# A change to a kernel

A Trainium2 kernel in raw Bass. Each change is traced through the code before it is run; then its result is given, and at the end why.

## The inputs

From the reference program:

~~~python
D_MODEL = 1024
BATCH = 1
SEQ = 256
DEPTH = 2
GRID_W = 64
CTX_LEN = 256
EPS = 1e-6
F_FLOOR = 1e-20
N_MOD = 6
HG_WIDTH = 512
HG_HEADS = 4
HG_DIM = HG_WIDTH // HG_HEADS
CHUNK = 16
SC_WIDTH = 512
SC_HALF = SC_WIDTH // 2
CONV_W = 3
IN_COLS = 5 * HG_WIDTH + 3 * SC_WIDTH
SPLITS = tuple(HG_WIDTH * i for i in range(1, 6)) + (5 * HG_WIDTH + SC_WIDTH, 5 * HG_WIDTH + 2 * SC_WIDTH)
PEER_HEADS = 8
PEER_QDIM = 256
PEER_HALF = PEER_QDIM // 2
N_KEYS = 128
N_EXPERTS = N_KEYS * N_KEYS
PEER_TOPK = 16
PEER_BLOCK = 128
DEPTH_2 = 4
N_MIXERS = 3
N_META = 16
NORM_EPS = 1e-6
FOX_HEADS = 16
FOX_HEAD_DIM = D_MODEL // FOX_HEADS
FOX_Q_BLOCK = 128
FOX_IN = 4 * D_MODEL + FOX_HEADS
GLA_HEADS = 4
GLA_DK = D_MODEL // 2 // GLA_HEADS
GLA_DV = D_MODEL // GLA_HEADS
GLA_GATE_RANK = 16
GLA_GATE_NORMALIZER = 16.0
GLA_CHUNK = 64
GLA_QK = GLA_HEADS * GLA_DK
GLA_V = GLA_HEADS * GLA_DV
GLA_IN = 2 * GLA_QK + 2 * GLA_V + GLA_GATE_RANK
GDN_HEADS = 8
GDN_DK = 128
GDN_DV = 128
def setup_inputs(seed=0):
    out = dict(first_inputs(seed))
    for name, value in second_inputs(seed + 1).items():
        if name != "x":
            out[name + "_2"] = value
    return out
def setup_inputs(seed=0):
    import zlib
    import numpy as np
    out = dict(_drawn_inputs(seed))
    spreads = {}
    factors = {'ctx': 2.673,
     'c_ctx': 3.692,
     'fox_q_gain_2': 8.0,
     'fox_k_gain_2': 8.0,
     'gla_o_gain_2': 4.93,
     'gdn_o_gain_2': 7.38}
    for name, (base, spread) in spreads.items():
        noise = np.random.default_rng([zlib.crc32(name.encode()), seed]).standard_normal(out[name].shape)
        drawn = base * np.exp(spread * noise) if base else spread * noise
        out[name] = __import__('jax').numpy.asarray(drawn.astype(out[name].dtype))
    for name, factor in factors.items():
        out[name] = (out[name] * factor).astype(out[name].dtype)
    return out
~~~

## The kernel

This version passes the check below. Parts that the changes do not touch are left out, as marked.

~~~python
import numpy as np
from collections import namedtuple
from contextlib import ExitStack, contextmanager
import concourse.bass as bass
from concourse import mybir
from concourse.alu_op_type import AluOpType as ALU
F32 = mybir.dt.float32
F32R = mybir.dt.float32r
I32 = mybir.dt.int32
U32 = mybir.dt.uint32
ACT = mybir.ActivationFunctionType
AX = mybir.AxisListType.X
# ... lines 13 to 16 left out
SEQ = 256
# ... lines 18 to 33 left out
KF = D_FF // P
# ... lines 35 to 59 left out
def constants():
# ... lines 61 to 70 left out
    put("pick2", sum((i[:, None] == np.arange(FOX_HEADS)[None, :] + r) for r in (0, 32, 64, 96)))
# ... lines 72 to 82 left out
    both[:, LEVELS - 1] += both[:, LEVELS]
    put("fwd", fwd.reshape(P, -1))
    put("iota", np.arange(TOPK)[None, :])
    return c, both.reshape(P, -1)
class Program:
# ... lines 88 to 99 stand in the diff
    if old:
        k.nc.clear_and_free_semaphores(old)
    else:
        k.nc.all_engine_barrier()
def sbuf(k, es, name, shape, dtype=F32):
# ... lines 105 to 118 left out
def plan_weights(a):
    units = []
    def chunks(w, order):
        for c in order:
            units.append((w[c], w.shape[-1]))
    for l in range(DEPTH):
        chunks(a.w_in[l], (*range(4, 12), *range(4), *range(12, 32)))
        if l == 0:
            for m in range(MOD_FIRST, DEPTH * 48):
                units.append((a.w_mod[m // 48][m % 48], D))
        chunks(a.w_out[l], range(8))
        chunks(a.peer_wq[l], range(16))
    for i in range(4):
# ... lines 132 to 140 left out
        for c in range(KD):
            for k0 in range(0, KF, KD):
                n = min(KD, KF - k0) * P
                units.append((a.w_down_2[i][c][:, k0 * P:k0 * P + n], n))
    return units
def load_unit(k, sp, u):
    if u < len(k.units):
        src, n = k.units[u]
        sp.dma_start(k.ring[:, u % RING, 0:n], src).then_inc(k.landed[u % RING], 16)
class Norm:
    signals = "squares added sum logged root scaled shifted"
    def __init__(self, k, x, T, gain, shift, out, scaled=False):
        self.k, self.x, self.T, self.gain, self.shift, self.out, self.scaled = k, x, T, gain, shift, out, scaled
# ... lines 154 to 159 left out
    def done(self, s):
        return s.scaled if self.shift is None else s.shifted
    def act_square(self, act, s, c):
        act.activation(self.sq[:, c, :], self.x[:, c, :], ACT.Square).then_inc(s.squares, 1)
# ... lines 164 to 166 left out
    def act_root(self, act, s):
        act.wait_ge(s.sum, 1)
        act.activation(self.rstd[:, :], self.bank, ACT.Ln, scale=1.0 / D, bias=self.k.eps[:, 0:1]).then_inc(s.logged, 1)
        act.wait_ge(s.logged, 1)
        act.activation(self.rstd[:, :], self.rstd[:, :], ACT.Exp, scale=-0.5).then_inc(s.root, 1)
    def act_shift(self, act, s, c):
        if self.shift is not None:
            if not self.scaled:
                act.wait_ge(s.scaled, c + 1)
# ... lines 176 to 178 left out
            last.then_inc(s.shifted, 1)
    def pe_sum(self, pe, s):
        pe.wait_ge(s.added, KD - 1)
        pe.matmul(self.bank, self.k.ones, self.total[:, :], start=True, stop=True).then_inc(s.sum, 1)
    def dve_add(self, dve, s):
        for c in range(1, KD):
            dve.wait_ge(s.squares, c + 1)
            if c > 1:
                dve.wait_ge(s.added, c - 1)
            dve.tensor_tensor(self.total[:, :], self.sq[:, 0, :] if c == 1 else self.total[:, :], self.sq[:, c, :],
                              ALU.add).then_inc(s.added, 1)
    def dve_scale(self, dve, s, c):
        if c == 0:
            dve.wait_ge(s.root, 1)
        if self.shift is not None:
# ... lines 194 to 198 left out
        last.then_inc(s.scaled, 1)
def rms_norm(k, name, x, T, gain, out, sp_side):
    norm = Norm(k, x, T, gain, None, out)
    with ExitStack() as es, stage(k, name, norm.signals + " loaded") as (block, s):
# ... lines 203 to 220 left out
class Steps:
# ... lines 222 to 224 left out
    def run(self, evicted):
        for _ in range(2):
            if self.need is not None and self.need <= evicted:
                self.need = next(self.program, None)
    def finish(self):
        while self.need is not None:
# ... lines 231 to 237 left out
def stream(k, name, outs, x, evict, signals="", gain=None, norm=None, split_x=None, ahead=True, tables=False,
           pe_side=nothing, act_side=nothing, dve_side=nothing, tail=3, pool_side=None, sp_side=None, sp_end=None):
    first, n_units = k.used, sum(o[0] for o in outs)
    k.used += n_units
    k.done += n_units
    made_from, k.made = k.made, min(len(k.units), k.used + (SPLIT - 1 if ahead else 0))
# ... lines 244 to 246 left out
    KT, T = x.shape[1], x.shape[2]
# ... lines 248 to 253 left out
    for u in range(n_units):
        here = []
        while gone < len(outs) and last_unit[gone] <= u and len(here) < 2 and (gain is None or u >= LAG):
            here.append(gone)
            gone += 1
        evictions.append(here)
        evicted.append(gone)
    evictions[-1] += range(gone, len(outs))
# ... lines 262 to 268 stand in the diff
            high, low = split_x
        if gain is not None:
            sq = k.H[:, :, 0:T]
            total = sbuf(k, es, "total", [P, T])
            total_bank = k.bank[SIDE_BANKS[1]][:, 0:T]
        rooted = norm is not None and not norm.scaled
        together = 3 if norm is not None else 1
# ... lines 276 to 278 left out
        def _(sp):
            if sp_side is not None:
# ... lines 281 to 284 left out
            if sp_end is not None:
                sp_end(sp, s)
        if pool_side is not None:
            @block.gpsimd
            def _(pool):
                pool_side(pool, s)
        @block.tensor
        def _(pe):
# ... lines 293 to 297 left out
            elif norm is not None:
                fill(k, pe, 10, 0)
            elif split_x is None:
                fill(k, pe, 4, 0)
            for u, (c, j) in enumerate(unit_of):
# ... lines 303 to 309 left out
                if u == 0 and together > 1:
                    for v in range(1, together):
                        pe.wait_ge(k.low_made, count(first + v))
                    for t in range(KD):
                        pe.wait_ge(s.x_low, t + 1)
                        ends = []
                        for v in range(together):
                            slot = (first + v) % SPLIT
                            for n_pass, (w, xx) in enumerate(((k.w_high, high), (k.w_high, low), (k.w_low, high))):
# ... lines 319 to 324 left out
                for i in range(min(KD, KT - j * KD)):
                    t = j * KD + i
                    if u == 0 and split_x is None:
                        pe.wait_ge(s.x_low, t + 1)
                    cols = slice(i * m, (i + 1) * m)
                    for n_pass, (w, xx) in enumerate(((k.w_high, high), (k.w_high, low), (k.w_low, high))):
# ... lines 331 to 333 left out
                if gain is not None and u == 2:
                    pe.wait_ge(s.added, KD - 1)
                    pe.matmul(total_bank, k.ones, total[:, :], start=True, stop=True).then_inc(s.sum, 1)
                if u == LAG:
                    if gain is not None or rooted:
                        pe.wait_ge(s.logged, 1)
# ... lines 340 to 342 left out
            if steps is not None:
# ... lines 344 to 474 left out
        rows = sbuf(k, es, "rows", [P, 2, 4 * P])
# ... lines 476 to 575 left out
class Modulation:
# ... lines 577 to 586 left out
        self.rows = sbuf(self.k, es, "rows", [P, 3 * P])
# ... lines 588 to 600 left out
    def turned(self, half):
# ... lines 602 to 644 left out
        for l, which in ((0, 1), (1, 0), (1, 1)):
# ... lines 646 to 650 left out
class HgrnSide:
    signals = "turned side_took sig gated fed logs order summed"
    def __init__(self, k, l, values, z, sums, low, gate):
        self.k, self.l, self.values, self.z, self.sums, self.low, self.gate = k, l, values, z, sums, low, gate
# ... lines 655 to 664 left out
    def act(self, act, s):
        k, l, z, sums, low = self.k, self.l, self.z, self.sums, self.low
        def gates(n):
            upper, lower = k.upper[:, l, n:n + 1], k.lower[:, l, n:n + 1]
# ... lines 669 to 678 left out
        def turned(c):
# ... lines 680 to 706 left out
    def dve(self, dve, s):
        k, sums, low = self.k, self.sums, self.low
        order = Order(dve, s.order)
# ... lines 710 to 741 left out
def hgrn_attention(k, q, key, bc, att, mod=None):
# ... lines 743 to 752 left out
    with ExitStack() as es, stage(k, "attend", "logged keyed minused neighbours apart decayed scaled scored copied took") as (block, s):
# ... lines 754 to 778 left out
        def _(act):
# ... lines 780 to 804 left out
            act.activation(grow(1), grow(1), ACT.Exp).then_inc(s.decayed, 1)
# ... lines 806 to 810 left out
            last.then_inc(s.decayed, 1)
# ... lines 812 to 821 left out
            last.then_inc(s.decayed, 1)
# ... lines 823 to 825 left out
        def _(dve):
            def factors(n):
                m = levels[n]
                if n >= 3:
                    dve.wait_ge(s.scored, n - 1)
                dve.wait_ge(s.decayed, n)
                dve.tensor_tensor(qh[:, n % 2, :, :], q, grow(m), ALU.mult).then_inc(s.scaled, 1)
            def take(m):
                dve.wait_ge(s.scored, at[m] + 1)
# ... lines 835 to 840 left out
            def differences(m):
# ... lines 842 to 845 left out
                last.then_inc(s.apart, 1)
# ... lines 847 to 853 left out
            dve.tensor_tensor(kh(0), key[:, 0, :, :], key[:, 1, :, :], ALU.add).then_inc(s.scaled, 1)
            dve.wait_ge(s.logged, 1)
# ... lines 856 to 862 left out
            for n in range(2, NS):
                factors(n)
                if levels[n - 1] == 2:
                    dve.wait_ge(s.copied, 1)
# ... lines 867 to 872 left out
        def _(pe):
            for n, m in enumerate(levels):
                pe.wait_ge(s.scaled, n + 1)
                if m in copied_before:
                    pe.wait_ge(s.copied, copied_before[m])
# ... lines 878 to 890 left out
                        else:
                            last = pe.matmul(bank[:, h * P:(h + 1) * P], keys, queries[:, t * P:(t + 1) * P], start=True, stop=True)
                last.then_inc(s.scored, 1)
                if mod:
                    mod.pe_group(pe, share[n])
# ... lines 896 to 902 stand in the diff
        sq = sbuf(k, es, "sq", [P, HG_HEADS * SEQ])
        rstd = sbuf(k, es, "rstd", [P, HG_HEADS * SEQ])
        if mod:
            @block.sync
            def _(sp):
                mod.sp(sp, share)
        @block.gpsimd
        def _(pool):
            if from_state:
                conv.run(pool, s)
            conv.give(pool, s, from_state)
        @block.vector
        def _(dve):
            order = Order(dve, s.order)
            if from_state:
                for d in range(2):
                    dve.wait_ge(s.grown, d + 1)
                    dve.tensor_tensor(grow[:, d, :, :], grow[:, d, :, :], q, ALU.mult).then_inc(s.fed, 1)
            dve.wait_ge(s.root, 1)
# ... lines 922 to 929 left out
        def _(act):
            if from_state:
                act.activation(grow[:, 0, :, :], bc[:, 0, :, :], ACT.Exp).then_inc(s.grown, 1)
                for h in range(HG_HEADS):
                    last = act.activation(grow[:, 1, h, :], bc[:, 1, h, :], ACT.Exp, bias=k.back_total[:, h:h + 1])
                last.then_inc(s.grown, 1)
            act.wait_ge(s.mixed, 1)
            for h in range(HG_HEADS):
                last = act.activation(sq[:, SEQ * h:SEQ * (h + 1)], k.bank[h][:, 0:SEQ], ACT.Square)
            last.then_inc(s.squares, 1)
            act.wait_ge(s.sums, 1)
            for n in range(2):
                last = act.activation(rstd[:, 512 * n:512 * (n + 1)], k.bank[4 + n][:, :], ACT.Ln, scale=1.0 / P, bias=k.eps[:, 0:1])
            last.then_inc(s.logged, 1)
            act.wait_ge(s.logged, 1)
            act.activation(rstd[:, :], rstd[:, :], ACT.Exp, scale=-0.5).then_inc(s.root, 1)
# ... lines 946 to 948 left out
        def _(pe):
# ... lines 950 to 956 left out
            if from_state:
                fill(k, pe, 4, BANKS - 3)
                for d in range(2):
                    pe.wait_ge(s.fed, d + 1)
                    for h in range(HG_HEADS):
                        last = mix(k.state[:, d, h, :], grow[:, d, h, :], h, False, d == 1)
            last.then_inc(s.mixed, 1)
            for g in late:
                mod.pe_group(pe, g)
            pe.wait_ge(s.squares, 1)
            for n in range(2):
                last = pe.matmul(k.bank[4 + n][:, :], k.ones, sq[:, 512 * n:512 * (n + 1)], start=True, stop=True)
            last.then_inc(s.sums, 1)
            if mod:
                mod.pe_turn(pe, 1 if from_state else 0)
            pe.wait_ge(s.logged, 1)
            fill(k, pe, 15, BANKS - 3)
# ... lines 974 to 980 stand in the diff
            @block.gpsimd
            def _(pool):
                conv.run(pool, s)
        @block.scalar
        def _(act):
            for h in range(HG_HEADS):
                act.activation(dec[:, 0, h, :], bc[:, 0, h, :], ACT.Exp, scale=-1.0, bias=bc[:, 0, h, SEQ - 1:SEQ])
            act.activation(dec[:, 1, :, :], bc[:, 1, :, :], ACT.Exp, scale=-1.0).then_inc(s.grown, 1)
# ... lines 989 to 993 left out
        def _(dve):
            dve.wait_ge(s.grown, 1)
            dve.tensor_tensor(dec[:, :, :, :], dec[:, :, :, :], key[:, :, :, :], ALU.mult).then_inc(s.fed, 1)
            for n in range(4):
                dve.wait_ge(s.turned, n + 1)
                dve.tensor_copy(turned[:, n // 2, n % 2, :, :],
                                k.bank[n][:, :].rearrange("p (h d) -> p h d", h=HG_HEADS)).then_inc(s.took, 1)
            dve.wait_ge(s.summed, 1)
# ... lines 1002 to 1004 left out
        def _(pe):
# ... lines 1006 to 1009 left out
            pe.wait_ge(s.fed, 1)
            for n in range(4):
# ... lines 1012 to 1014 left out
                last.then_inc(s.turned, 1)
# ... lines 1016 to 1018 left out
            for d in range(2):
                for h in range(HG_HEADS):
                    for i in range(2):
                        last = pe.matmul(k.bank[4 + d][:, h * P:(h + 1) * P], turned[:, i, d, h, :],
                                         k.v[:, s0 // P + i, h * P:(h + 1) * P], start=(i == 0), stop=(i == 1))
            last.then_inc(s.summed, 1)
class ShortConv:
# ... lines 1026 to 1031 left out
    def run(self, pool, s):
        u, y, product = self.u, self.y, self.product
        order = Order(pool, s.conv)
# ... lines 1035 to 1050 left out
    def give(self, pool, s, from_state):
        if from_state:
            pool.wait_ge(s.grown, 2)
# ... lines 1054 to 1063 left out
def token_mixer_1(k, l, norm):
    with ExitStack() as es:
        proj = sbuf(k, es, "proj", [P, 28, TWO])
        H = k.H
# ... lines 1068 to 1081 left out
        for n, s0 in enumerate((0, SEQ)):
# ... lines 1083 to 1085 left out
            with ExitStack() as inner:
# ... lines 1087 to 1091 left out
                conv = ShortConv(k, l, n == 1, part(16), part(20), part(24), H[:, 4:8, s0:s0 + SEQ])
# ... lines 1093 to 1112 left out
        self.lowest = sbuf(k, es, "lowest", [P, 4])
# ... lines 1114 to 1191 left out
def peer(k, a, l, tiles, norm):
    H = k.H
    with ExitStack() as es:
# ... lines 1195 to 1197 left out
        with ExitStack() as inner:
# ... lines 1199 to 1218 left out
            stream(k, "peer_wq", [(1, P, 0, T)] * (2 * PEER_HEADS), H[:, :, T0:T0 + T],
                   lambda dve, c, bank, s: dve.tensor_copy(qr[:, c, :], bank[:, 0:T]), norm=norm, ahead=False,
                   signals="keys scored scores step spread chosen", pe_side=pe_side, act_side=act_side, dve_side=dve_side, sp_side=sp_side)
        hT = sbuf(k, es, "hT", [P, len(tiles), D])
        peer_experts(k, a, l, tiles, qr, hT, choice)
def peer_experts(k, a, l, tiles, qr, hT, choice):
# ... lines 1225 to 1230 left out
    with ExitStack() as es, stage(k, "experts", slots + " hturned hrows scored took step chosen spread grown weights dotted "
                                  "gelu weighed diag summed out_rows turned added") as (block, s):
        landed = [s.landed0, s.landed1, s.landed2, s.landed3, s.landed4, s.landed5, s.landed6, s.landed7]
        rows = sbuf(k, es, "rows", [P, SLOTS - 2, 2 * D])
# ... lines 1235 to 1243 left out
        keys, scores, expert, top, lowest = choice.keys, choice.scores, choice.expert, choice.top, choice.lowest
# ... lines 1245 to 1416 left out
def project_residual_2(k, name, x, n_units=1, split_x=None, t0=0, out=None):
    T = T2 - t0
# ... lines 1419 to 1445 left out
def head_norms(k, name, sets, ones, width, mean=True, gated=None):
    chunks = [(x, c) for x, _ in sets for c in range(KD)]
    with ExitStack() as es, stage(k, name, "squares summed logged root normed") as (block, s):
# ... lines 1449 to 1472 left out
        def _(dve):
            for n in range(0, len(chunks), 2):
                dve.wait_ge(s.root, n // 2 + 1)
                x, c = chunks[n]
                dve.scalar_tensor_tensor(out=x[:, c:c + 2, :], in0=x[:, c:c + 2, :], scalar=sets[n // KD][1], in1=rstd[:, n:n + 2, :],
                                         op0=ALU.mult, op1=ALU.mult).then_inc(s.normed, 1)
            if gated is not None:
                out, gate = gated
                dve.wait_ge(s.normed, len(chunks) // 2)
                dve.tensor_tensor(out, sets[0][0], gate, ALU.mult)
def fox(k, a, j, gain):
    H = k.H
    with ExitStack() as es:
# ... lines 1486 to 1490 left out
        with ExitStack() as inner:
# ... lines 1492 to 1496 left out
            normed = [(q[:, c, :], k.qgain[:, 0:1]) for c in range(KD)] + [(kk[:, c, :], gk) for c in range(KD)]
            NN = len(normed)
            side_bank = lambda n: k.bank[SIDE_BANKS[n % 2]][:, 0:T2]
            turn_pe, turn_act = turn_values(k, values, v, 1 + NN, NN)
            def evict(dve, c, bank, s, root):
                if c == 0:
                    return dve.tensor_tensor(f[:, 0, :], bank[0:FOX_HEADS, 0:T2], root[0:FOX_HEADS, :], ALU.mult)
                c -= 1
                return dve.tensor_tensor((q, kk, values, gate)[c // KD][:, c % KD, :], bank[:, 0:T2], root[:, :], ALU.mult)
# ... lines 1506 to 1513 left out
            def act_side(act, s):
# ... lines 1515 to 1520 left out
                for n in range(NN + 3):
                    yield n + 2
                    if n < NN:
# ... lines 1524 to 1526 left out
                        act.activation(sq[:, n % 3, :], normed[n][0], ACT.Square).then_inc(s.head_squares, 1)
                    if 2 <= n < NN + 2:
                        act.wait_ge(s.head_summed, n - 1)
                        if n >= 6:
                            act.wait_ge(s.normed, n - 5)
# ... lines 1532 to 1541 left out
            def dve_side(dve, s):
# ... lines 1543 to 1553 left out
                for n in range(NN):
                    yield n + 7
                    dve.wait_ge(s.head_root, n + 1)
                    part, g = normed[n]
                    dve.scalar_tensor_tensor(out=part, in0=part, scalar=g, in1=rstd[:, n % 4, :], op0=ALU.mult, op1=ALU.mult).then_inc(s.normed, 1)
            stream(k, "fox_in", [(1, FOX_HEADS, 0, T2)] + [(1, P, 0, T2)] * 32, k.Y[:, :, :], evict, gain=gain, tables=True, tail=10,
                   signals="order absd expd lned head_squares head_summed head_root normed side_took turned",
# ... lines 1561 to 1563 left out
    project_residual_2(k, "fox_out", H[:, :, t0:T2], t0=t0)
def fox_attention(k, q, kk, v, gate, f):
    H = k.H
    steps = []
    for g in range(4):
        steps += [("last", g), ("pair", 2 * g), ("pair", 2 * g + 1)]
# ... lines 1570 to 1576 stand in the diff
        c_rows = sbuf(k, es, "c_rows", [P, T2], F32R)
        pick = sbuf(k, es, "pick", [P, FOX_HEADS], F32R)
        pick_last = sbuf(k, es, "pick_last", [P, 4 * P], F32R)
        pr = sbuf(k, es, "pr", [P, 3, 2, 384])
        pT = sbuf(k, es, "pT", [P, 2, 2, 384])
# ... lines 1582 to 1598 left out
        def _(pool):
            for ap in (end_high, end_low):
                pool.tensor_copy(ap[:, :, :], k.causal[:, 0:P].unsqueeze(1).broadcast_to([P, KD, P])).then_inc(s.cleared, 1)
            pool.tensor_copy(c_rows[:, :], k.causal[:, 0:1].broadcast_to([P, T2])).then_inc(s.cleared, 1)
            pool.tensor_copy(pick_last[:, :], k.causal[:, 0:1].broadcast_to([P, 4 * P])).then_inc(s.cleared, 1)
        def score(pe, n):
            kind, h = steps[n]
            if n >= 2:
                pe.wait_ge(s.lowest, rows_to[n - 1])
            if kind == "last":
                bank = score_bank(n, 0)
                pe.wait_ge(s.low, 4 * (h + 1))
                if n == 0:
                    pe.wait_ge(s.ends_low, 4)
# ... lines 1613 to 1617 left out
                pe.matmul(bank[:, 0:T2], pick_last[:, h * P:(h + 1) * P], c_rows[:, :], start=False, stop=True).then_inc(s.scored, 1)
# ... lines 1619 to 1626 left out
            last.then_inc(s.scored, 1)
        def turn(pe, n):
            kind, h = steps[n]
            if n >= 1:
                pe.wait_ge(s.copied, rows_to[n])
            for r in range(rows_of[n]):
                pe.wait_ge(s.normed, rows_to[n] + r + 1)
# ... lines 1634 to 1636 left out
                last.then_inc(s.turned, 1)
        def mix(pe, n):
# ... lines 1639 to 1641 left out
            pe.wait_ge(s.copied, rows_to[n + 1])
            if pair >= 2:
                pe.wait_ge(s.gated, pair - 1)
# ... lines 1645 to 1656 left out
            last.then_inc(s.mixed, 1)
        @block.tensor
        def _(pe):
            fill(k, pe, 20, BANKS - 1)
            pe.wait_ge(s.cleared, 4)
# ... lines 1662 to 1762 left out
def gla(k, a, gain):
    H = k.H
    NH = 4
    with ExitStack() as es:
# ... lines 1767 to 1770 left out
        low = sbuf(k, es, "low", [16, T2])
# ... lines 1772 to 1775 left out
        with ExitStack() as inner:
# ... lines 1777 to 1790 left out
            def pool_side(pool, s):
                pool.memset(att[:, :, :, :], 0.0)
            def pe_side(pe, s):
                for h in range(NH):
# ... lines 1795 to 1798 left out
                    pe.matmul(side_bank(h), alpha[:, h * P:(h + 1) * P], low[:, :], start=True, stop=True).then_inc(s.made, 1)
# ... lines 1800 to 1836 left out
            stream(k, "gla_in", [(1, 16, 0, T2)] + [(1, P, 0, T2)] * 24, k.Y[:, :, :], evict, gain=gain, tables=True, tail=10,
                   signals="made biased order ready expd lned side_took turned",
                   pe_side=pe_side, act_side=act_side, dve_side=dve_side, pool_side=pool_side)
        gla_attention(k, q, kk, b, att)
        with ExitStack() as es2, stage(k, "gla_mix", "mixed dve_took squares summed logged root") as (block, s):
# ... lines 1842 to 1844 left out
            def _(pe):
                fill(k, pe, 4, BANKS - 1)
                for c in range(KD):
# ... lines 1848 to 1851 left out
                    last.then_inc(s.mixed, 1)
                pe.wait_ge(s.squares, KD)
                pe.wait_ge(s.dve_took, KD)
# ... lines 1855 to 1857 left out
                last.then_inc(s.summed, 1)
                fill(k, pe, 18, BANKS - 1)
            @block.scalar
            def _(act):
                for c in range(KD):
                    act.wait_ge(s.mixed, c + 1)
                    act.activation(sq[:, c, :], k.bank[c][:, 0:T2], ACT.Square).then_inc(s.squares, 1)
                act.wait_ge(s.summed, 1)
                for h in range(NH):
                    last = act.activation(rstd[:, h, :], k.bank[h][:, 0:T2], ACT.Ln, scale=1.0 / (2 * P), bias=k.eps[:, 0:1])
                last.then_inc(s.logged, 1)
                act.wait_ge(s.logged, 1)
                act.activation(rstd[:, :, :], rstd[:, :, :], ACT.Exp, scale=-0.5).then_inc(s.root, 1)
            @block.vector
            def _(dve):
                gain = k.small("gla_o_gain_2")
                for c in range(KD):
                    dve.wait_ge(s.squares, c + 1)
                    dve.scalar_tensor_tensor(out=o[:, c, :], in0=k.bank[c][:, 0:T2], scalar=gain[:, c % 2:c % 2 + 1],
                                             in1=r[:, c, :], op0=ALU.mult, op1=ALU.mult).then_inc(s.dve_took, 1)
                dve.wait_ge(s.dve_took, KD)
                dve.wait_ge(s.root, 1)
                for c in range(KD):
                    dve.tensor_tensor(H[:, c, 0:T2], o[:, c, :], rstd[:, c // 2, :], ALU.mult)
    project_residual_2(k, "gla_out", H[:, :, 0:T2])
def gla_attention(k, q, kk, b, att):
# ... lines 1884 to 1890 stand in the diff
        def spans(kind, l):
            if kind == "level":
                m = 1 << l
                n = whole if 2 * m <= META else full_tiles
                view = lambda ap, side: halves(ap[:, :, 0:n], m, side)
# ... lines 1896 to 1908 left out
        def _(pool):
            for j in range(1, len(steps)):
                view, middle, near, far = spans(*steps[j])
                if j >= 3:
                    pool.wait_ge(s.scaled, j - 1)
                out = dif[:, j % 2, :, :]
                pool.tensor_tensor(view(out, 0), middle(b[:, :, :]).broadcast_to(near), view(b[:, :, :], 0), ALU.subtract)
                pool.tensor_tensor(view(out, 1), view(b[:, :, :], 1), middle(b[:, :, :]).broadcast_to(far), ALU.subtract).then_inc(s.apart, 1)
        @block.scalar
        def _(act):
            for j in range(1, len(steps)):
                view, *_ = spans(*steps[j])
                act.wait_ge(s.apart, j)
# ... lines 1922 to 1924 left out
                last.then_inc(s.decayed, 1)
        @block.vector
        def _(dve):
            order = Order(dve, s.order)
            def factors(j):
                if j >= 2:
                    dve.wait_ge(s.scored, j - 1)
                ks, qs = kh[:, j % 2, :, :], qh[:, j % 2, :, :]
                if j == 0:
                    dve.tensor_copy(ks, kk[:, :, :])
                    dve.tensor_copy(qs, q[:, :, :]).then_inc(s.scaled, 1)
                    return
                view, *_ = spans(*steps[j])
                dve.wait_ge(s.decayed, j)
                d = dif[:, j % 2, :, :]
                dve.tensor_tensor(view(ks, 0), view(kk[:, :, :], 0), view(d, 0), ALU.mult)
                dve.tensor_tensor(view(qs, 1), view(q[:, :, :], 1), view(d, 1), ALU.mult).then_inc(s.scaled, 1)
            def take(j):
                kind, l = steps[j]
                dve.wait_ge(s.scored, j + 1)
# ... lines 1945 to 1954 left out
            def take_diag():
                dve.wait_ge(s.scored, 1)
# ... lines 1957 to 1970 left out
        def _(pe):
            for j in range(len(steps)):
                pe.wait_ge(s.scaled, j + 1)
# ... lines 1974 to 1980 left out
                last.then_inc(s.scored, 1)
            fill(k, pe, 5, 3)
def gdn(k, a, gain):
    H = k.H
    NH = GDN_HEADS
    with ExitStack() as es:
        qkv = sbuf(k, es, "qkv", [P, 24, T2])
        gate = sbuf(k, es, "gate", [P, NH, T2])
        rows = sbuf(k, es, "rows", [NH, 7, T2])
        with ExitStack() as es1:
# ... lines 1991 to 2002 left out
            def dve_side(dve, s):
                def normed(n):
# ... lines 2005 to 2025 left out
                for j in range(12):
                    yield 2 * j + 5
                    for back in (1, 2, 3):
                        if back == 1:
                            dve.wait_ge(s.last_tap, j + 1)
                        else:
                            dve.wait_ge(s.tap, 2 * j + back - 1)
# ... lines 2033 to 2035 left out
                        last.then_inc(s.tap if back < 3 else s.convolved, 1)
# ... lines 2037 to 2045 left out
            def act_side(act, s):
# ... lines 2047 to 2054 left out
                def squares(j):
# ... lines 2056 to 2058 left out
                def root(n):
                    if n < total_qk:
                        act.wait_ge(s.head_summed, n + 1)
                        if n >= 8:
                            act.wait_ge(s.normed, (n - 8) // 2 + 1)
# ... lines 2064 to 2073 left out
                for j in range(10):
# ... lines 2075 to 2079 left out
                    if j >= 3:
                        yield 2 * j + 5
                        squares(j - 3)
                yield 23
                squares(NH - 1)
                load_tables(act)
                for n in range(total_qk + 1):
                    yield 24 + n // 2
                    root(n)
# ... lines 2089 to 2100 left out
            stream(k, "gdn_in", [(1, NH, 0, T2)] * 2 + [(1, P, 0, T2)] * 32, k.Y[:, :, :], evict, gain=gain, tables=True, tail=10,
                   signals="order ready expd lned tap last_tap convolved silued head_squares head_summed head_root normed side_took",
                   pe_side=pe_side, act_side=act_side, dve_side=dve_side)
        o = sbuf(k, es, "o", [P, NH, T2])
        with ExitStack() as es2:
            A, U, X, XT = (sbuf(k, es2, n, [P, NH, T2]) for n in ("A", "U", "X", "XT"))
# ... lines 2107 to 2111 left out
            gdn_prepare(k, qkv, rows, A, U, X, XT, qg, last_decay, column, kT, vT, o)
            gdn_inverse(k, U, X, XT, o)
            pairs = lambda ap: ap[:, :, :].rearrange("p h t -> p (h t)")[:, 0:2 * D].rearrange("p (i h d) -> p i h d", i=2, h=NH)
            gdn_steps(k, qkv, A, XT, qg, last_decay, column, kT, vT, gate, o, pairs(X)[:, 0], pairs(X)[:, 1], pairs(U))
        head_norms(k, "o_norm", [(o[:, :, :], k.small("gdn_o_gain_2")[:, 0:1])], k.ones, P, gated=(H[:, :, 0:T2], gate[:, :, :]))
# ... lines 2117 to 2119 left out
def gdn_prepare(k, qkv, rows, A, U, X, XT, qg, last_decay, column, kT, vT, grow):
    NH = GDN_HEADS
    q, kk, v = (qkv[:, c * NH:(c + 1) * NH, :] for c in range(3))
    jobs = [(what, i, g) for i in range(3) for what, g in (("fade", 0), ("both", 0), ("fade", 1), ("both", 1), ("grow", 0), ("grow", 1),
                                                           ("kq", 0), ("kq", 1), ("kk", 0), ("kk", 1), ("kT", 0), ("kT", 1), ("vT", 0), ("vT", 1))]
    halves_of = (slice(0, 64), slice(64, P))
# ... lines 2126 to 2132 stand in the diff
        later = sbuf(k, es, "later", [P, P], F32R)
        fade, both = X, XT
        took = (s.dve_took, s.act_took)
        @block.gpsimd
        def _(pool):
            pool.tensor_copy(sums[:, :, :], k.causal[:, 0:1].unsqueeze(1).broadcast_to([P, 2, T2])).then_inc(s.cleared, 1)
            for i, (t0, n) in enumerate(TILES2):
                cols = slice(t0, t0 + n)
                pool.wait_ge(s.act_took, 6 * i + 6)
                pool.tensor_tensor(qg[:, :, cols], q[:, :, cols], grow[:, :, cols], ALU.mult)
        @block.vector
        def _(dve):
            for n, row in enumerate((32, 96)):
                dve.wait_ge(s.high, n + 1)
                dve.tensor_tensor(sums[row:row + NH, :, :], rows[:, 2:4, :], sums[row - 32:row - 32 + NH, :, :].bitcast(F32), ALU.subtract).then_inc(s.low, 1)
            dve.wait_ge(s.columns, 1)
            dve.tensor_copy(column[:, 0:2, :, :], k.bank[7][:, 0:6 * NH].rearrange("p (i r h) -> p i r h", i=2, r=3))
            dve.tensor_copy(column[0:META, 2, :, :], k.bank[7][0:META, 6 * NH:9 * NH].rearrange("p (r h) -> p r h", r=3)).then_inc(s.coled, 1)
            dve.wait_ge(s.coled, 1)
            for j, (what, i, g) in enumerate(jobs):
# ... lines 2153 to 2155 left out
                dve.wait_ge(s.filled, j + 1)
                bank = k.bank[j % BANKS]
                if what in ("kq", "kk"):
                    out, by = ((A, fade), (U, both))[what == "kk"]
                    if g == 0:
                        dve.wait_ge(s.act_took, 6 * i + 4)
                    part = lambda ap: four(ap, g)[0:n, :, t0:t0 + n]
                    dve.tensor_tensor(part(out), heads4(bank, n, n), part(by), ALU.mult).then_inc(s.dve_took, 1)
                else:
                    out, row = ((kT, 1), (vT, 0))[what == "vT"]
                    col = column[0:n, i, row, 4 * g:4 * g + 4].unsqueeze(2).broadcast_to([n, 4, P])
                    dve.tensor_tensor(out[0:n, i, 4 * g:4 * g + 4, :], heads4(bank, n, P), col, ALU.mult).then_inc(s.dve_took, 1)
            t0, n = TILES2[1]
            dve.wait_ge(s.act_took, 12)
            dve.tensor_copy(last_decay[:, :], grow[:, :, t0 + n - 1])
        @block.scalar
        def _(act):
            load_tables(act)
            act.wait_ge(s.cleared, 1)
            for row in (0, 64):
                act.copy(sums[row:row + NH, :, :], rows[:, 2:4, :]).then_inc(s.high, 1)
# ... lines 2177 to 2179 left out
            act.copy(later[:, :], k.const("decay_incl")).then_inc(s.eyes, 1)
            act.activation(rows[:, 4, :], rows[:, 1, :], ACT.Exp)
            act.activation(rows[:, 6, :], rows[:, 3, :], ACT.Exp)
            act.activation(rows[:, 5, :], rows[:, 5, :], ACT.Exp).then_inc(s.rowed, 1)
            for j, (what, i, g) in enumerate(jobs):
# ... lines 2185 to 2187 left out
                act.wait_ge(s.filled, j + 1)
# ... lines 2189 to 2191 left out
                last.then_inc(s.act_took, 1)
        @block.tensor
        def _(pe):
            def room(j):
                old = j - BANKS
                if old >= 0:
                    pe.wait_ge(took[on_act[old]], sum(x == on_act[old] for x in on_act[:old + 1]))
                if j == 7:
                    pe.wait_ge(s.coled, 1)
# ... lines 2201 to 2203 left out
            pe.wait_ge(s.eyes, 1)
            pe.wait_ge(s.low, 2)
            for j, (what, i, g) in enumerate(jobs):
# ... lines 2207 to 2218 left out
                for h in range(4):
                    hh = 4 * g + h
                    at = slice(h * P, h * P + n)
                    if what == "fade":
                        for r, half in enumerate(halves_of):
                            pe.matmul(banks[r][0:n, at], picked(pick, half, hh, n), sums[half, r, cols], start=False, stop=False)
                        ends = [pe.matmul(banks[r][0:n, at], sums[half, 0, cols], picked(minus, half, hh, n), start=False, stop=(h == 3))
                                for r, half in enumerate(halves_of)]
                    elif what == "grow":
                        ends = [pe.matmul(banks[r][:, at], picked(pick, half, 4 * r + h, P), sums[half, 0, cols], start=True, stop=True)
# ... lines 2229 to 2233 left out
                if what in ("fade", "grow"):
                    for end in ends:
                        end.then_inc(s.filled, 1)
                else:
                    last.then_inc(s.filled, 1)
                if j == 4:
                    pe.wait_ge(s.rowed, 1)
# ... lines 2241 to 2243 left out
                    last.then_inc(s.columns, 1)
def gdn_inverse(k, U, X, XT, Z):
# ... lines 2246 to 2251 left out
    final = lambda l, i: l == levels(i) - 1
    FIRST = sum(l == 0 for l, _, _ in steps)
    rows_of = (slice(0, HALF), slice(HALF, P))
    upper, lower_rows = rows_of
    n_of = lambda i: P if i < 2 else META
# ... lines 2257 to 2263 stand in the diff
        meta = sbuf(k, es, "meta", [META, NH, 2, META])
        Uc = Z[:, :, P + META:2 * P + META]
        pair = X[:, :, 0:2 * P].rearrange("p h (w t) -> p h w t", w=2)
        fours = lambda g: slice(4 * g, 4 * g + 4)
        def u_part(i, g):
# ... lines 2269 to 2295 left out
        def _(pool):
            pool.wait_ge(s.masks, 1)
            for j, (l, i, g) in enumerate(steps):
# ... lines 2299 to 2301 left out
                if l == 0 and i == 0:
                    pool.wait_ge(s.cut_dve, 1)
                if l == 0 and i == 1:
                    pool.wait_ge(s.cut_act, 1)
                if l == 1:
                    pool.wait_ge(s.took, at[0, i, g] + 1)
                elif l > 1:
                    pool.wait_ge(s.lower, at[l - 1, i, g] + 1 - FIRST)
                allowed = mask[0:n_of(i), l, 0:n].unsqueeze(1).broadcast_to([n_of(i), 4, n])
                pool.tensor_tensor(part(UM, i, g), u_part(i, g), allowed, ALU.mult).then_inc(s.masked, 1)
        @block.tensor
        def _(pe):
            def turn(j):
# ... lines 2315 to 2317 left out
                if j >= 3:
                    pe.wait_ge(s.back, j - 2)
# ... lines 2320 to 2323 left out
                last.then_inc(s.turned, 1)
            def lower(j):
                l, i, g = steps[j]
                n = m_of(i)
                if l < TOP:
                    pe.wait_ge(s.masked, j + 1)
                if l == 1:
                    pe.wait_ge(s.back, at[0, i, g] + 1)
                else:
                    pe.wait_ge(s.took, at[l - 1, i, g] + 1)
                if j >= FIRST + 2:
                    pe.wait_ge(s.copied, j - 1 - FIRST)
# ... lines 2336 to 2344 left out
                last.then_inc(s.lower, 1)
            def join(j):
                l, i, g = steps[j]
                n = m_of(i)
                pe.wait_ge(s.copied, j + 1 - FIRST)
# ... lines 2350 to 2486 left out
def swiglu(k, gain, t0=0, out=None):
    T = T2 - t0
    with ExitStack() as es:
        high, low = (sbuf(k, es, n, [P, KF, T], F32R) for n in ("hidden_high", "hidden_low"))
# ... lines 2491 to 2535 left out
        before = gain("norm_mix_2", i)
# ... lines 2537 to 2555 left out
        k.lower = sbuf(k, es, "lower", [P, DEPTH, 8])
# ... lines 2557 to 2571 left out
        k.units = plan_weights(a)
# ... lines 2573 to 2606 left out
def lay_out(i):
    A = {}
# ... lines 2609 to 2638 left out
def kernel(**inputs):
# ... lines 2640 to 2642 left out
    A = lay_out(inputs)
# ... lines 2644 to 2649 left out
~~~

## The check

Each version is built for the chip and then run in the instruction-level simulator with its race detector on. The run must end, and the outputs must be finite and agree with the reference within bounds. A version can fail by a data race, a semaphore race, a deadlock, NaN or inf, wrong values, a read of memory that it has not written, or a refusal by the build. The simulator fills memory that was never written with NaN and refuses most reads of bytes that still belong to an earlier tile.

## Change 1, to the kernel above

~~~diff
--- before.py
+++ after.py
@@ -88,12 +88,12 @@
     def __init__(self, nc):
         self.nc, self.stages, self.used, self.done, self.signals = nc, 0, 0, 0, []
 @contextmanager
-def stage(k, name, signals):
+def stage(k, name, signals, pool_computes=False):
     k.stages += 1
     sems = [k.nc.alloc_semaphore(f"{name}_{s}_{k.stages}") for s in signals.split()]
     settle(k, 2)
     k.signals.append(sems)
-    with k.nc.Block() as block:
+    with k.nc.Block(no_gpsimd_drain=not pool_computes) as block:
         yield block, namedtuple("Signals", signals)(*sems)
 def settle(k, kept):
     old = k.signals.pop(0) if len(k.signals) >= kept else []
@@ -262,7 +262,8 @@
     before = lambda u: evicted[u - 1] if u > 0 else 0
     def width(u):
         return k.units[u][1]
-    with ExitStack() as es, stage(k, name, "x_high x_low took squares added sum logged root scaled shifted " + signals) as (block, s):
+    with ExitStack() as es, stage(k, name, "x_high x_low took squares added sum logged root scaled shifted " + signals,
+                                  pool_computes=pool_side is not None) as (block, s):
         if split_x is None:
             high, low = (sbuf(k, es, n, [P, KT, T], F32R) for n in ("x_high", "x_low"))
         else:
@@ -896,7 +897,7 @@
 def hgrn_outputs(k, s0, q, gate, key, bc, att, from_state, out, conv, mod=None):
     share = mod.share(4 if from_state else 2) if mod else ()
     early, late = (share[:2], share[2:]) if from_state else (share[:0], share)
-    with ExitStack() as es, stage(k, "outputs", "grown fed mixed squares sums logged root order conv") as (block, s):
+    with ExitStack() as es, stage(k, "outputs", "grown fed mixed squares sums logged root order conv", pool_computes=True) as (block, s):
         if from_state:
             conv.place(es)
         grow = sbuf(k, es, "grow", [P, 2, HG_HEADS, SEQ])
@@ -974,7 +975,7 @@
 def hgrn_states(k, s0, key, bc, mod=None, conv=None):
     share = mod.share(4) if mod else ()
     early, late = share[:2], share[2:]
-    with ExitStack() as es, stage(k, "states", "grown fed turned took summed conv") as (block, s):
+    with ExitStack() as es, stage(k, "states", "grown fed turned took summed conv", pool_computes=True) as (block, s):
         dec = sbuf(k, es, "dec", [P, 2, HG_HEADS, SEQ])
         turned = sbuf(k, es, "turned", [P, 2, 2, HG_HEADS, P])
         if conv:
@@ -1570,7 +1571,7 @@
     NS = len(steps)
     rows_of = [1 if kind == "last" else 2 for kind, _ in steps]
     rows_to = [sum(rows_of[:n]) for n in range(NS + 1)]
-    with ExitStack() as es, stage(k, "attention", "cleared ends_high ends_low high low rows scored lowest exped rcp normed turned copied mixed gated") as (block, s):
+    with ExitStack() as es, stage(k, "attention", "cleared ends_high ends_low high low rows scored lowest exped rcp normed turned copied mixed gated", pool_computes=True) as (block, s):
         q_high, q_low = (sbuf(k, es, n, [P, KD, 2 * P], F32R) for n in ("q_high", "q_low"))
         end_high, end_low = (sbuf(k, es, n, [P, KD, P], F32R) for n in ("end_high", "end_low"))
         k_high, k_low = (sbuf(k, es, n, [P, KD, T2], F32R) for n in ("k_high", "k_low"))
@@ -1884,7 +1885,7 @@
     NH = 4
     whole, full_tiles = T2, 2 * P
     steps = [("diag", 0)] + [("level", l) for l in range(LEVELS)] + [("cross", 0), ("cross", 1)]
-    with ExitStack() as es, stage(k, "gla_attend", "apart decayed scaled scored took order") as (block, s):
+    with ExitStack() as es, stage(k, "gla_attend", "apart decayed scaled scored took order", pool_computes=True) as (block, s):
         dif = sbuf(k, es, "dif", [P, 2, NH, T2])
         kh = sbuf(k, es, "kh", [P, 2, NH, T2])
         qh = sbuf(k, es, "qh", [P, 2, NH, T2])
@@ -2126,7 +2127,7 @@
     on_act = [what in ("fade", "both", "grow") for what, _, _ in jobs]
     count = lambda j, what: sum(w == what for w, _, _ in jobs[:j + 1])
     four = lambda ap, g: ap[:, 4 * g:4 * g + 4, :]
-    with ExitStack() as es, stage(k, "gdn_prepare", "high low cleared columns coled rowed eyes filled act_took dve_took") as (block, s):
+    with ExitStack() as es, stage(k, "gdn_prepare", "high low cleared columns coled rowed eyes filled act_took dve_took", pool_computes=True) as (block, s):
         sums = sbuf(k, es, "sums", [P, 2, T2], F32R)
         pick, minus = (sbuf(k, es, n, [P, NH], F32R) for n in ("pick", "minus"))
         eye = sbuf(k, es, "eye", [P, P], F32R)
@@ -2257,7 +2258,7 @@
     m_of = lambda i: HALF if i < 2 else META
     tiles = lambda i: rows_of if i < 2 else (slice(0, META),)
     cols_of = lambda i: slice(HALF * i, HALF * i + m_of(i))
-    with ExitStack() as es, stage(k, "gdn_inverse", "masks units cut_dve cut_act masked lower copied joined took turned back") as (block, s):
+    with ExitStack() as es, stage(k, "gdn_inverse", "masks units cut_dve cut_act masked lower copied joined took turned back", pool_computes=True) as (block, s):
         UM = sbuf(k, es, "UM", [P, NH, P + META])
         mask = sbuf(k, es, "mask", [P, TOP, HALF])
         unit = sbuf(k, es, "unit", [P, HALF])
~~~

### Trace

1. The hunks, in order.
- `stage` gains `pool_computes=False`, and its block becomes `k.nc.Block(no_gpsimd_drain=not pool_computes)`. The hunk touches the Pool drain at a stage's end, and with it every stage's buffers and semaphores.
- `stream` passes `pool_computes=pool_side is not None`.
- `hgrn_outputs` passes True. Its Pool buffers belong to `conv`, with semaphores `s.conv` and `s.grown`.
- `hgrn_states` passes True, with `conv.run` on Pool.
- `fox_attention` passes True. Pool writes `end_high`, `end_low`, `c_rows`, `pick_last`.
- `gla_attention` passes True. Pool writes `dif`.
- `gdn_prepare` passes True. Pool writes `sums` and `qg`.
- `gdn_inverse` passes True. Pool writes `UM`.
No shape, index, bank or allocation changes. Every string of signals stays the same.

2. Binding of the flag. With the default, `not pool_computes` is True, so the Pool drain is skipped. With True it is False, so the drain stays. The sense is right. The six constant True sites keep the drain, and so does `stream` when `pool_side` is given. `stage` is wrapped by `@contextmanager`, which forwards keywords. In `stream`, `pool_side` is a parameter of the function, so it is bound at the `with`.

3. What a drain guards. The Trainium skill's PSUM page says that the sequencer waits only for earlier instructions to be dispatched, and that a drain waits for the engine to go idle. A barrier entered by Pool without a drain therefore says nothing about a Pool compute still in flight. The question for each stage is whether Pool has a compute at its end that no waited semaphore covers.

4. `gdn_prepare` is the sharpest case. Pool runs three trips, i = 0, 1, 2, waiting for `s.act_took` at 6, 12 and 18. Each trip does `pool.tensor_tensor(qg[:, :, cols], ...)` with no `then_inc`. Nothing in this stage but the end of the block orders those writes before `gdn_steps`, which takes `qg`. The stage passes True, so the drain remains and this closes.

5. `gla_in`: `pool.memset(att[:, :, :, :], 0.0)` has no increment, and `gla_attention(k, q, kk, b, att)` follows. The call passes `pool_side=pool_side`, so `pool_side is not None` is True and the drain remains. Closed by that expression.

6. `hgrn_states` and `hgrn_outputs`. `conv.run(pool, s)` goes through `Order(pool, s.conv)`, and `conv.give` runs on Pool in `hgrn_outputs` in both forms of `from_state`. The last write of `give` is left out, and whether it carries an increment cannot be seen. Both stages hold True whatever `conv` is, so their end is as before. When `hgrn_states` has `conv=None` it has no Pool body, and the kept drain is idle.

7. `fox_attention`. Pool makes four increments of `s.cleared` (two from the loop, one for `c_rows`, one for `pick_last`), and PE does `pe.wait_ge(s.cleared, 4)`. It is covered even inside the stage, and the flag is True as well.
`gla_attention`: `dif` for j = 1 up to the last cross step carries `then_inc(s.apart, 1)`, and ScalarE waits for `s.apart` at j. The first of the two tensor_tensors in a trip has no increment of its own, but the flag is True, so the end of the stage does not change.
`gdn_inverse`: each `UM` write increments `s.masked`, and PE waits for `j + 1` when `l < TOP`. The flag is True.

8. Among the stages that now lose the drain: `rms_norm`, `attend`, every `stream` without `pool_side`, `head_norms`, `gla_mix`, `experts`, and the stage of `gdn_steps`, whose line is left out. `gla_mix` prints tensor, scalar and vector bodies. Printed `head_norms` shows a vector body. `attend` names act, dve and pe: `differences(m)` increments `s.apart` in the vector block, so the subtraction that Pool does in `gla_attend` is on VectorE here. A `stream` opens `@block.gpsimd` only under `if pool_side is not None`. With no Pool instruction in a block, a Pool drain had nothing of that block to wait for.

9. Could an earlier stage's Pool work reach over an undrained stage? A flagged stage drains Pool at its own end, so nothing from it is in flight when an unflagged block begins. The chain `gdn_prepare` (True), `gdn_inverse` (True), `gdn_steps` hands over idle at each step. Closed.

10. `experts` is the suspicious one. The signals `landed0` to `landed7` and the buffer `rows` `[P, SLOTS - 2, 2 * D]` point to gathered expert rows. The Trainium skill's DMA page gives indirect DMA to GPSIMD, so Pool very probably issues them there. Does the removed drain protect those? The DMA's data is proved landed by its completion semaphore at the full 16. A consumer that reads a slot must be ordered after the gather that fills it, for instance by a wait for `landed[slot]`, and a gather that has landed has also finished reading its indices. Whether every last gather has such a wait, and whether Pool computes there, lies in lines 1245 to 1416, which are left out. On the printed lines nothing shows a Pool compute in that stage.

11. Semaphore clears. `settle(k, 2)` runs after the new semaphores are allocated and before the new list is appended. With stages n-2 and n-1 in the list, it pops n-2 and calls `clear_and_free_semaphores(old)`. Could a Pool increment or wait of n-2 be unfinished? For a flagged n-2, its own drain has ended the increments. For an unflagged one without a Pool body there are none. For `experts`, a full stage, n-1, lies between its end and the clear. Its landings would be late only if no one waits for them, which the printed lines do not show. Does the clear order against Pool's waits? A wait is executed in program order on Pool's sequencer before Pool passes the end of the block, drained or not. For the first stages the list is short, `old` is empty and `all_engine_barrier()` runs as before.

12. Memory reuse. `ExitStack` in the `with` is entered before `stage`, so the stage's block exits first and the buffers are freed afterwards. For a flagged stage Pool is idle by then. `rows` in `experts` is reused by the next stage's buffers. The writers are the gathers, covered by `landed`, and the readers are the engines, whose ends this change does not touch.

13. Weighing. No printed stage with Pool compute lacks the flag. The two Pool writes with no semaphore, `qg` in `gdn_prepare` and `att` in `gla_in`, both stay under a drain. The riskiest new state is `experts` ending without one, where the `landed` semaphores are what must order the gathers. The remaining doubt is its left-out Pool body and the left-out stages. The riskiest access among the printed lines is the read of `qg` after `gdn_prepare`, closed by `pool_computes=True`. The forecast is a pass.

Verdict before the run: it passes the check (chance of passing: 82 in 100).

### Result

The version passed the check. It also gave the right result on a Trainium2 chip.

## Why change 1 passed

A near version failed with a data race:

~~~text
RaceCondition: Single-core race (core 0)
WRITE(pair_55) without proper synchronization with prior op READ(y_43) which is Pool instruction #14, but this WRITE is only synchronized with Pool instructions through #13.
Prior Instruction I-2510 :  PL TensorTensor out=[dt.float32@H_7_set+2048:[[4096, 128], [512, 4], [1, 256]]] in=[dt.float32@y_43_set:[[1024, 128], [1, 1024]], dt.float32@proj_28_set+10240:[[14336, 128], [512, 4], [1, 256]]] op=AluOpType.mult 
[cut]
~~~

From that version to this one (the hunks that bear on the fault; 6 others are left out):

~~~diff
--- before.py
+++ after.py
@@ -89,10 +89,10 @@
         self.nc, self.stages, self.used, self.done, self.signals = nc, 0, 0, 0, []
 @contextmanager
-def stage(k, name, signals):
+def stage(k, name, signals, pool_computes=False):
     k.stages += 1
     sems = [k.nc.alloc_semaphore(f"{name}_{s}_{k.stages}") for s in signals.split()]
     settle(k, 2)
     k.signals.append(sems)
-    with k.nc.Block(no_gpsimd_drain=True) as block:
+    with k.nc.Block(no_gpsimd_drain=not pool_computes) as block:
         yield block, namedtuple("Signals", signals)(*sems)
 def settle(k, kept):
@@ -897,5 +898,5 @@
     share = mod.share(4 if from_state else 2) if mod else ()
     early, late = (share[:2], share[2:]) if from_state else (share[:0], share)
-    with ExitStack() as es, stage(k, "outputs", "grown fed mixed squares sums logged root order conv") as (block, s):
+    with ExitStack() as es, stage(k, "outputs", "grown fed mixed squares sums logged root order conv", pool_computes=True) as (block, s):
         if from_state:
             conv.place(es)
~~~

The rule comes from the message: a later write into reused bytes must be ordered after the last Pool read of them. In the near version every stage used `Block(no_gpsimd_drain=True)`. The race was between `WRITE(pair_55)` and Pool instruction #14 (I-2510), a mult that reads `y_43` and `proj_28_set+10240` and writes `H_7_set+2048`. The write was ordered only through #13.

The offsets name the site. 10240 is chunk 20 of `proj` at 512 columns each, passed as `part(20)`. 2048 is chunk 4 of `H`, the output `H[:, 4:8, s0:s0+SEQ]` at s0 = 0. It is therefore the gated output of `ShortConv`, likely issued by `conv.give` at the end of `hgrn_outputs`. Its last write is left out.

This version passes `pool_computes=True` there, and `no_gpsimd_drain=not pool_computes` keeps the drain, so Pool is idle before the block ends and before the bytes of `y` can go to `pair`. The Trainium skill's PSUM page says that a drain waits for the engine to go fully idle. The other Pool stages with printed bodies are flagged too, and `stream` derives its flag from `pool_side`. The unflagged stages with printed bodies show no Pool compute.

The trace in hindsight. The forecast was right. Step 6 decided it: it found `conv.give` at the end of `hgrn_outputs`, could not see its last increment, and closed the doubt by the True flag. The near message confirms that a `ShortConv` product lacked cover there without a drain. Step 13's "The two Pool writes with no semaphore" holds for the printed lines: the first `dif` write of each trip in `gla_attend` has no increment of its own, as step 7 said, but the next Pool instruction increments `s.apart`, and the message counts Pool instructions as covered through a number. `qg` and `att` have no such later increment printed in their stages. The numbers 6, 12 and 18 in step 4, four increments in step 7 and six constant sites in step 2 recount correctly. Step 10 rested on left-out lines and a guess that Pool issues the gathers. The pass settles for the simulator that `experts` needs no Pool drain, and the chip run gave the right result.

To carry over. When a change drops the Pool drain at stage ends, list every stage in which Pool computes, and check that each last Pool access is covered by a kept drain or a waited increment before its bytes are reused.
